# A change to a kernel

A Trainium2 kernel in raw Bass. Each change is traced through the code before it is run; then its result is given, and at the end why.

## The inputs

From the reference program:

~~~python
D_MODEL = 1024
BATCH = 1
SEQ = 1024
DEPTH = 2
DEC_BATCH = 8
DEC_SEQ = 4
PAST_LEN = 1024
PAGE_SIZE = 128
N_MIXERS = 2
N_SWA_LAYERS = (DEPTH + 1) // 2
N_MLA_LAYERS = DEPTH // 2
SWA_HEADS = 16
SWA_KV_HEADS = 4
SWA_GROUP = SWA_HEADS // SWA_KV_HEADS
SWA_HEAD_DIM = 64
WINDOW = 128
SWA_BLOCK = WINDOW
MLA_HEADS = 16
MLA_Q_LORA = 384
MLA_KV_LORA = 256
MLA_NOPE = 64
MLA_ROPE = 32
MLA_V = 64
MLA_Q_BLOCK = 128
ROPE_THETA = 10000.0
N_GROUPS = 8
EXPERTS_PER_GROUP = 8
N_EXPERTS = N_GROUPS * EXPERTS_PER_GROUP
TOP_K = 2
D_EXPERT = 256
MOE_BLOCK = 128
RMS_EPS = 1e-6
NEG_INF = -1e30
kernel_name = 'hybrid_swa_mla_hmoe_step'
~~~

The reference program's inputs, by name, type and shape:

~~~text
x_prompt: float32 [1, 1024, 1024]
x_sample: float32 [8, 4, 1024]
cache_swa_k: float32 [1, 8, 128, 4, 64]
cache_swa_v: float32 [1, 8, 128, 4, 64]
cache_mla_latent: float32 [1, 80, 128, 256]
cache_mla_krope: float32 [1, 80, 128, 32]
page_table: int32 [8, 8]
norm_attn: float32 [2, 1024]
norm_ffn: float32 [2, 1024]
norm_final: float32 [1024]
swa_w_qkv: float32 [1, 1024, 1536]
swa_b_qkv: float32 [1, 1536]
swa_sinks: float32 [1, 16]
swa_w_o: float32 [1, 1024, 1024]
swa_b_o: float32 [1, 1024]
mla_w_dqkv: float32 [1, 1024, 672]
mla_norm_q: float32 [1, 384]
mla_norm_kv: float32 [1, 256]
mla_w_uq: float32 [1, 384, 1536]
mla_w_uk: float32 [1, 256, 16, 64]
mla_w_uv: float32 [1, 256, 16, 64]
mla_w_o: float32 [1, 1024, 1024]
moe_w_group: float32 [2, 1024, 8]
moe_b_group: float32 [2, 8]
moe_w_expert: float32 [2, 1024, 64]
moe_b_expert: float32 [2, 64]
moe_w_gate: float32 [2, 64, 1024, 256]
moe_w_up: float32 [2, 64, 1024, 256]
moe_w_down: float32 [2, 64, 256, 1024]
~~~

## The kernel

This version passes the check below. Parts that the changes do not touch are left out, as marked.

~~~python
from contextlib import ExitStack
import numpy as np
import concourse.bass as bass
from concourse import mybir
F32 = mybir.dt.float32
I32 = mybir.dt.int32
ACT = mybir.ActivationFunctionType
ALU = mybir.AluOpType
AX = mybir.AxisListType
P = 128
D = 1024
SEQ = 1024
NB = 8
NT = 4
NS = NB * NT
PT = SEQ // P
TILES = PT + 1
ROWS = TILES * P
KC = D // P
HEADS = 16
KVH = 4
GRP = HEADS // KVH
HD = 64
WIN = 128
QKV = (HEADS + 2 * KVH) * HD
KVW = KVH * HD
QL = 384
KVL = 256
NOPE = 64
ROPE = 32
QD = NOPE + ROPE
DQ = QL + KVL + ROPE
PAGE = 128
PAGES = 8
NG = 8
EPG = 8
NE = NG * EPG
DE = 256
HALF = P // 2
EPAIRS = NE // 2
MAXOV = 32
OVPAIRS = MAXOV // 2
NCOL = EPAIRS + OVPAIRS
RING = 3
EPS = 1e-6
NEG = -1e30
SLOPES = [2.0 ** (-8.0 * h / HEADS) for h in range(1, HEADS + 1)]
PAD_ROW = 4096
def shape_constants():
    q = np.arange(P)[:, None]
    k = np.arange(2 * WIN)[None, :]
    dist = q + WIN - k
    ok = (dist >= 0) & (dist < WIN)
    swap = lambda a: np.roll(a, WIN, axis=1)
    later = np.where(ok, -dist, NEG)
    first = np.where(ok & (k >= WIN), -dist, NEG)
    sb = np.zeros((P, WIN + NT))
    for g in range(KVH):
        for j in range(GRP):
            for t in range(NT):
# ... lines 61 to 67 stand in the diff
    inv = np.power(np.float32(10000.0), -np.arange(ROPE // 2, dtype=np.float32) * np.float32(2.0) / np.float32(ROPE))
    ang = (pos[:, :, None] * inv.astype(np.float32)).astype(np.float32).astype(np.float64)
    rope = np.stack([np.cos(ang), np.sin(ang)], axis=2)
    valid = np.ones((P, TILES))
    valid[NS:, PT] = 0.0
    aid = (np.arange(TILES)[None, :] * P + q) * 2.0 + 1.0
    f = lambda a: np.ascontiguousarray(a, dtype=np.float32)
    return {
        "c_ident": f(np.eye(P)),
        "c_before": f(np.arange(P)[:, None] < np.arange(P)[None, :]),
        "c_iota": f(np.broadcast_to(np.arange(P), (P, P))),
# ... lines 79 to 85 stand in the diff
        "c_rank": f(np.broadcast_to(EPG - np.arange(EPG), (P, EPG))),
    }
def over_tiles(eng, body):
    body(0, 0, False)
    body(1, 1, False)
    with eng.Fori(2, PT - 1, 2) as t:
        body(t, 0, False)
        body(t + 1, 1, False)
    body(PT, 0, True)
def nth(t, s):
    return (t - s + 2) * 8
def wait_if(eng, sem, n):
    if not isinstance(n, int) or n > 0:
        eng.wait_ge(sem, n)
def wait_apart(eng, sem, n, passed):
    eng.wait_ge(sem, n)
    eng.sem_inc(passed, 1)
class Chain:
    def __init__(self, eng, sem, per_tile=0):
        self.eng, self.sem, self.per_tile, self.base, self.n = eng, sem, per_tile, 0, 0
    def tile(self, t):
        self.base, self.n = t * self.per_tile, 0
    def link(self, ins):
        self.n += 1
        ins.then_inc(self.sem, 1)
        self.eng.wait_ge(self.sem, self.base + self.n)
# ... lines 112 to 115 left out
class Phase:
# ... lines 117 to 123 left out
    def sb(self, name, shape, dt=F32):
        return self.stack.enter_context(self.nc.sbuf_tensor(self.tag + name, shape, dt))
    def ps(self, name, shape, dt=F32):
        return self.stack.enter_context(self.nc.psum_tensor(self.tag + name, shape, dt))
    def sem(self, name):
        self.taken.append(self.nc.alloc_semaphore(self.tag + name))
        return self.taken[-1]
    def sems(self, name, n):
        return [self.sem(f"{name}{i}") for i in range(n)]
def setup_phase(nc, io, dram, cst):
    with ExitStack() as stack:
        c = Phase(nc, stack, "s_")
        zeros = c.sb("zeros", [P, 2 * D])
        loaded, zeroed, stored = c.sem("loaded"), c.sem("zeroed"), c.sem("stored")
        block = stack.enter_context(nc.Block())
        @block.sync
        def _(eng):
            names = ["ident", "before", "iota", "causal", "rope", "valid", "aid", "rank"]
# ... lines 142 to 145 left out
        def _(eng):
            eng.wait_ge(zeroed, 1)
            pad = P - NS
            y = dram["expert_rows"].rearrange("(t k) d -> t (k d)", k=2)
            eng.dma_start(y[SEQ + NS:ROWS, :], zeros[0:pad, :]).then_inc(stored, 16)
            eng.dma_start(dram["x0"][NS:P, :], zeros[0:pad, 0:D]).then_inc(stored, 16)
            eng.dma_start(dram["x0"][0:NS, :], io["x_sample"].rearrange("b t d -> (b t) d")).then_inc(stored, 16)
# ... lines 153 to 157 left out
def swa_attention_phase(nc, io, dram, cst, space, outer):
    ident = cst["ident"]
    oT_all = space["oT"]
    PAIRS = HEADS // 2
    NU = PAIRS * PT
    with ExitStack() as stack:
        c = Phase(nc, stack, "a_")
        gain = c.sb("gain", [P, D])
        bias = c.sb("bias", [P, QKV])
# ... lines 167 to 173 left out
        ps_s = c.ps("ps_s", [P, 2, 2, 512])
        ps_p = c.ps("ps_p", [P, 4, P])
        ps_o = c.ps("ps_o", [P, 4, P])
        with ExitStack() as inner:
# ... lines 178 to 190 left out
            pT = c.sb("pT", [P, 2, 2, 2, 2, P])
            nm, den, tmp, esink = (c.sb(n, [P, HEADS]) for n in ("nm", "den", "tmp", "esink"))
            rdw = c.sb("rdw", [P, 2, 8, HD])
            rdB = c.sb("rdB", [P, 2, 4, P])
            w_in, small_in = c.sems("w_in", 3), c.sem("small_in")
            x_in = c.sems("x_in", 2)
            sq_done, ms_done, rms_done, h_done = (c.sem(n) for n in ("sq_done", "ms_done", "rms_done", "h_done"))
            t_made, t_done = c.sem("t_made"), c.sem("t_done")
            qkv_made, q_done, kv_done, klast_done = c.sem("qkv_made"), c.sem("q_done"), c.sem("kv_done"), c.sem("klast_done")
            s_made, s_done, p_done = c.sem("s_made"), c.sem("s_done"), c.sem("p_done")
            pT_made, pT_done, o_made, o_done = (c.sem(n) for n in ("pT_made", "pT_done", "o_made", "o_done"))
            es_in, es_done, rden_done = c.sem("es_in"), c.sem("es_done"), c.sem("rden_done")
            chain, kv_out = c.sem("chain"), c.sem("kv_out")
# ... lines 204 to 214 left out
            def _(eng):
# ... lines 216 to 218 left out
                for n in (2, 0, 1):
                    for k in range(0, KC, 2):
                        cols = slice(512 * n, 512 * n + 512)
                        eng.dma_start(w[:, k:k + 2, cols], wv[:, k:k + 2, cols]).then_inc(w_in[n], 16)
                    if n == 2:
                        eng.dma_start(x[:, 1, :], xp[1]).then_inc(x_in[1], 16)
                for t in range(2, TILES):
                    eng.wait_ge(h_done, t - 1)
                    eng.dma_start(x[:, t % 2, :], xp[t] if t < PT else dram["x0"][:]).then_inc(x_in[t % 2], 16)
# ... lines 228 to 233 left out
            def _(eng):
                eng.dma_start(gain[:], io["norm_attn"][0:1, :].partition_broadcast(P)).then_inc(small_in, 16)
                eng.dma_start(bias[:], io["swa_b_qkv"].partition_broadcast(P)).then_inc(small_in, 16)
                eng.dma_start(sink[:], io["swa_sinks"].partition_broadcast(P)).then_inc(small_in, 16)
                eng.dma_start(dist[:], io["c_swa_dist"]).then_inc(small_in, 16)
# ... lines 239 to 245 left out
                def turned(key, t):
                    eng.wait_ge(t_made, rounds[key, t] + 1)
                    src = ps_t[:].rearrange("p (c j) -> p c j", c=4)
# ... lines 249 to 258 left out
                def exps(m):
# ... lines 260 to 264 left out
                    for j in range(2):
                        hh = 2 * i + j
                        eng.activation(p[:, m % 2, j, :], s[:, m % 2, j, :], ACT.Exp,
                                       bias=nm[:, hh:hh + 1], accum_out=den[:, hh:hh + 1]).then_inc(p_done, 1)
# ... lines 269 to 416 left out
            def _(eng):
# ... lines 418 to 483 left out
                def turn(m):
                    eng.wait_ge(p_done, 2 * m + 2)
                    wait_if(eng, pT_done, m)
                    for j in range(2):
                        for b in range(2):
                            ins = eng.transpose(ps_p[:, 2 * j + b, :], p[:, m % 2, j, WIN * b:WIN * b + WIN], ident[:])
                    ins.then_inc(pT_made, 1)
# ... lines 491 to 549 left out
def swa_sample_attention(nc, io, dram, cst, oT_all, w_o, stack, q, klast, v, sink, ps_t, ps_q, ps_s, ps_p, ps_o):
    ident = cst["ident"]
    NK = WIN + NT
    with ExitStack() as inner:
# ... lines 554 to 557 left out
        bias = c.sb("bias", [P, NK])
# ... lines 559 to 562 left out
        nm, den, es, rden = (c.sb(n, [P, NB]) for n in ("nm", "den", "es", "rden"))
        pT = c.sb("pT", [P, NB, P])
        pnT = c.sb("pnT", [NT, NB, P])
# ... lines 566 to 568 left out
        s_made, s_added, chain, exped = c.sem("s_made"), c.sem("s_added"), c.sem("chain"), c.sem("exped")
        block = inner.enter_context(nc.Block())
        @block.sync
        def _(eng):
# ... lines 573 to 582 left out
            for n in range(2):
                for k in range(0, KC, 2):
                    cols = slice(512 * n, 512 * n + 512)
# ... lines 586 to 589 left out
        def _(eng):
            eng.wait_ge(cleared, 1)
            for g in range(KVH):
                for j in range(GRP):
                    r = 32 * g + NT * j
                    src = io["swa_sinks"][0:1, GRP * g + j:GRP * g + j + 1].partition_broadcast(NT)
# ... lines 596 to 603 left out
        def _(eng):
# ... lines 605 to 611 left out
            for g in range(KVH):
                src = ps_o[0:HD].rearrange("p a j -> p (a j)").rearrange("p (g j b t) -> p g j b t", g=KVH, j=GRP, b=NB)
# ... lines 614 to 616 left out
            src = ps_p[0:HD, 0, :].rearrange("p (g b t) -> p g b t", g=KVH, b=NB)
# ... lines 618 to 645 left out
            for cc in range(HEADS // 2):
                src = ps_o[:].rearrange("p a j -> p (a j)")[:, 0:KC * NS].rearrange("p (g b c t) -> p g c b t", g=KVH, b=NB, c=2)
                eng.tensor_copy(oT_all[:, cc, SEQ:SEQ + NS].rearrange("p (b t) -> p b t", b=NB), src[:, cc // 2, cc % 2]).then_inc(copied, 1)
        @block.tensor
        def _(eng):
# ... lines 651 to 666 left out
            for b in range(NB):
                bank = (ps_s[:, 0, 0, :], ps_s[:, 0, 1, :], ps_s[:, 1, 0, :])[b // 3]
# ... lines 669 to 683 left out
            flat = ps_o[:].rearrange("p a j -> p (a j)")
            for g in range(KVH):
                for b in range(NB):
                    at = (g * NB + b) * 2 * NT
# ... lines 688 to 694 left out
def tail_phase(nc, io, dram, cst, layer, space, lg, gates, loaded):
    ident = cst["ident"]
    T = TILES
    ORDER = [0, PT] + list(range(1, PT))
    oT_all, xr, w_o, misc = space["oT"], space["xr"], space["w_o"], space["misc"]
# ... lines 700 to 704 left out
    with ExitStack() as stack:
# ... lines 706 to 737 left out
        cols = c.sb("cols", [P, 2, EPAIRS])
# ... lines 739 to 754 left out
        w_in, small_in, wiped = c.sems("w_in", 2), c.sem("small_in"), c.sem("wiped")
# ... lines 756 to 762 left out
        (xT_made, xT_done, gu_made, act_done, h_done, hT_made, hT_done, y_made, y0_done, y1_done, ov_in, ov_made, over_done) = (
            c.sem(n) for n in ("xT_made", "xT_done", "gu_made", "act_done", "h_done", "hT_made", "hT_done",
                               "y_made", "y0_done", "y1_done", "ov_in", "ov_made", "over_done"))
# ... lines 766 to 769 left out
        NSMALL = 6 if layer == 0 else 5
# ... lines 771 to 1190 left out
        def _(eng):
# ... lines 1192 to 1259 left out
            def turn(k):
                eng.wait_ge(xg_in[k % 3], 16 * (k // 3) + 16)
                if k:
                    eng.wait_ge(xT_done, k)
                for i in range(KC):
                    ins = eng.transpose(ps_x[:, P * i:P * i + P], xg[:, k % 3, i::KC], ident[:])
                ins.then_inc(xT_made, 1)
# ... lines 1267 to 1337 left out
def mla_projection_phase(nc, io, dram, cst, gates, cT, krT, c_sample, w_uv):
    ident = cst["ident"]
    with ExitStack() as stack:
# ... lines 1341 to 1364 left out
        w_in, wq_in, wv_in, small_in = c.sem("w_in"), c.sem("wq_in"), c.sem("wv_in"), c.sem("small_in")
# ... lines 1366 to 1581 left out
def mla_prompt_phase(nc, io, dram, cst, cT, krT, oT_all, w_uv):
    GROUPS = ((7, 0, 6, 1), (5, 2, 4, 3))
    PLACE = {6: 0, 7: 1, 0: 2, 1: 3, 2: 0, 3: 1, 4: 2, 5: 3}
    UNITS = [(g, n, s) for g in range(2) for n in GROUPS[g] for s in range(2)]
    NU = len(UNITS)
    PAIRS = HEADS // 2
    RD_AT, KEYS_AT = (9, 1), 11
    ident = cst["ident"]
    SC = float(QD) ** -0.5
# ... lines 1591 to 1604 left out
    with ExitStack() as stack:
# ... lines 1606 to 1611 left out
        pT = [c.sb("pT0", [P, 2, 20, P]), c.sb("pT1", [P, 2, 24, P])]
        nm = c.sb("nm", [P, 2, NU])
        den = c.sb("den", [P, 2, 4, 2])
        rden = c.sb("rden", [P, 2, 4, 2])
        rdw = c.sb("rdw", [P, 2, 4, 2, HD])
        rdB = c.sb("rdB", [P, 2, 512])
        ps_s = c.ps("ps_s", [P, 2, SEQ])
        ps_p = c.ps("ps_p", [P, SEQ])
        ps_o = c.ps("ps_o", [P, 2, 512])
        wk_in, rot_in = c.sem("wk_in"), c.sem("rot_in")
        q_in = c.sems("q_in", 2)
        (v_made, v_done, kn_made, kn_done, s_made, nm_done, p_done, pT_made, pT_done, rden_done, rd_made, rd_done, chain) = (
            c.sem(n) for n in ("v_made", "v_done", "kn_made", "kn_done", "s_made", "nm_done", "p_done", "pT_made",
                               "pT_done", "rden_done", "rd_made", "rd_done", "chain"))
        o_made, o_done = c.sems("o_made", 2), c.sems("o_done", 2)
# ... lines 1627 to 1638 left out
        def _(eng):
# ... lines 1640 to 1645 left out
            def exps(m):
# ... lines 1647 to 1653 left out
                eng.activation(p[:, m % 2, 0:width], ps_s[:, m % 2, 0:width], ACT.Exp, bias=nm[:, 1, m % NU:m % NU + 1], scale=SC,
                               accum_out=den[:, g, PLACE[n], s:s + 1]).then_inc(p_done, 1)
# ... lines 1656 to 1662 left out
            def recips_out(r):
# ... lines 1664 to 1666 left out
                eng.copy(rdB[:, r % 2, :], ps_p[:, 0:512]).then_inc(rd_done, 1)
# ... lines 1668 to 1682 left out
        def _(eng):
            ch = Chain(eng, chain)
            def keys_out(cc):
                eng.wait_ge(kn_made, cc + 1)
                eng.tensor_copy(kT[0:NOPE, cc % 2, 1, :], ps_p[NOPE:P, :]).then_inc(kn_done, 1)
            def probs_out(m):
# ... lines 1689 to 1691 left out
                eng.wait_ge(pT_made, m + 1)
                wait_if(eng, o_made[g], m // NU)
                eng.tensor_copy(pT[g][:, s, blocks(n), :], ps_p[:, 0:P * n + P].rearrange("p (t j) -> p t j", j=P)).then_inc(pT_done, 1)
            def recips(r):
                eng.wait_ge(p_done, 8 * r + 8)
                wait_if(eng, rd_made, r - 1)
                ch.link(eng.reciprocal(rden[:, r % 2], den[:, r % 2]))
                eng.tensor_copy(rdw[:, r % 2], rden[:, r % 2].unsqueeze(3).to_broadcast([P, 4, 2, HD])).then_inc(rden_done, 1)
            def rows_out(r):
                cc, g = r // 2, r % 2
                eng.wait_ge(rd_done, r + 1)
                eng.wait_ge(o_made[g], cc + 1)
                if g:
                    eng.tensor_tensor(oT_all[:, cc, 2 * P:6 * P], ps_o[:, 1, :], rdB[:, 1, :], ALU.mult).then_inc(o_done[1], 1)
                else:
                    ch.link(eng.tensor_tensor(oT_all[:, cc, 6 * P:SEQ], ps_o[:, 0, 0:2 * P], rdB[:, 0, 0:2 * P], ALU.mult))
                    eng.tensor_tensor(oT_all[:, cc, 0:2 * P], ps_o[:, 0, 2 * P:], rdB[:, 0, 2 * P:], ALU.mult).then_inc(o_done[0], 1)
            keys_out(0)
            for m in range(NU * PAIRS):
# ... lines 1711 to 1713 left out
                eng.wait_ge(s_made, m + 1)
                ch.link(eng.tensor_tensor(ps_s[:, m % 2, P * n:width], ps_s[:, m % 2, P * n:width], cst["causal"][:], ALU.add))
                ch.link(eng.tensor_reduce(nm[:, 0, u:u + 1], ps_s[:, m % 2, 0:width], AX.X, ALU.max, negate=True))
                eng.tensor_scalar(nm[:, 1, u:u + 1], nm[:, 0, u:u + 1], SC, None, ALU.mult).then_inc(nm_done, 1)
# ... lines 1718 to 1731 left out
        def _(eng):
# ... lines 1733 to 1746 left out
            def scores(m):
# ... lines 1748 to 1752 left out
                if m >= 2:
                    eng.wait_ge(p_done, m - 1)
                for a in range(0, P * (n + 1), 512):
                    b = min(a + 512, P * (n + 1))
                    ins = eng.matmul(ps_s[:, m % 2, a:b], qT[:, cc % 2, s, P * n:P * n + P], kT[:, cc % 2, s, a:b], start=True, stop=True)
                ins.then_inc(s_made, 1)
            def turn(m):
                g, n, s = UNITS[m % NU]
                eng.wait_ge(p_done, m + 1)
                for t in range(n + 1):
                    ins = eng.transpose(ps_p[:, P * t:P * t + P], p[:, m % 2, P * t:P * t + P], ident[:])
                ins.then_inc(pT_made, 1)
            def recips_turn(r):
                eng.wait_ge(rden_done, r + 1)
                for i in range(4):
                    ins = eng.transpose(ps_p[:, P * i:P * i + P], rdw[:, r % 2, i].rearrange("p s d -> p (s d)"), ident[:])
                ins.then_inc(rd_made, 1)
            def values(r, i):
                cc, g = r // 2, r % 2
                if i == 0:
                    eng.wait_ge(pT_done, 8 * r + 8)
                    wait_if(eng, o_done[g], cc)
                steps = products(g)
                t = {0: (0, 1, 2, 4, 5, 6), 1: (0, 1, 2, 3, 4, 5)}[g][i]
                for n, (a, b, at, start, stop) in enumerate(steps[i]):
                    key = t
                    if g == 0:
                        key = a // 2 if a < 16 else (a - 16) // 2
                    for s in range(2):
                        h0 = HD * (2 * cc + s)
                        ins = eng.matmul(ps_o[HD * s:HD * s + HD, g, P * at:P * (at + b - a)], v[:, key, h0:h0 + HD],
                                         pT[g][:, s, a:b, :], start=start, stop=stop)
                if i == 5:
                    ins.then_inc(o_made[g], 1)
# ... lines 1787 to 1792 left out
            for m in range(NU * PAIRS):
# ... lines 1794 to 1799 left out
                    if r >= 0 and u % 8 < 6:
                        values(r, u % 8)
                    if m + 2 < NU * PAIRS:
                        scores(m + 2)
                    if after_keys:
                        eng.wait_ge(kn_done, 2 * cc + 4)
                    if after_rd:
                        eng.wait_ge(rd_done, 2 * cc + 1 if u == RD_AT[0] + 1 else 2 * cc)
                eng.wait_ge(pT_done, m)
                turn(m)
                if not special:
                    if m + 2 < NU * PAIRS:
                        scores(m + 2)
                    if r >= 0 and u % 8 < 6:
                        values(r, u % 8)
                if u == RD_AT[0] or (u == RD_AT[1] and cc):
                    eng.wait_ge(pT_done, m + 1)
                    recips_turn(r)
                if u == KEYS_AT and cc + 1 < PAIRS:
                    eng.wait_ge(pT_done, m + 1)
                    keys(cc + 1)
            eng.wait_ge(pT_done, NU * PAIRS)
            recips_turn(2 * PAIRS - 1)
# ... lines 1823 to 2014 stand in the diff
    with ExitStack() as stack:
        c = Phase(nc, stack, "f_")
        gain = c.sb("gain", [P, D])
        x = c.sb("x", [P, 2, D])
        yr = c.sb("yr", [P, 2, 2, D])
        out = c.sb("out", [P, 2, D])
        junk = c.sb("junk", [P, D])
        ss, ms, rms, rstd = (c.sb(n, [P, 2, 1]) for n in ("ss", "ms", "rms", "rstd"))
        small_in, chain = c.sem("small_in"), c.sem("chain")
        x_in, stored = c.sems("x_in", 2), c.sems("stored", 2)
        x3_done, sq_done, ms_done, rms_done, y_done = (c.sem(n) for n in ("x3_done", "sq_done", "ms_done", "rms_done", "y_done"))
        block = stack.enter_context(nc.Block())
        rows = dram["x_ffn"].rearrange("(t p) d -> t p d", p=P)
        ys = dram["expert_rows"].rearrange("(t p k) d -> t p k d", p=P, k=2)
        prompt = io["o_y_prompt"][0].rearrange("(t p) d -> t p d", p=P)
        @block.sync
        def _(eng):
            def body(t, sl, last):
                wait_if(eng, y_done, t - 1)
                eng.dma_start(x[:, sl, :], rows[t]).then_inc(x_in[sl], 16)
                eng.dma_start(yr[:, sl], ys[t]).then_inc(x_in[sl], 16)
            over_tiles(eng, body)
        @block.scalar
        def _(eng):
            eng.dma_start(gain[:], io["norm_final"].rearrange("(a d) -> a d", a=1).partition_broadcast(P)).then_inc(small_in, 16)
            def body(t, sl, last):
                eng.wait_ge(x3_done, t + 1)
                wait_if(eng, sq_done, t)
                eng.activation(junk[:], x[:, sl, :], ACT.Square, accum_out=ss[:, sl, :]).then_inc(sq_done, 1)
                eng.wait_ge(ms_done, t + 1)
                eng.activation(rms[:, sl, :], ms[:, sl, :], ACT.Sqrt).then_inc(rms_done, 1)
                eng.wait_ge(y_done, t + 1)
                if last:
                    eng.dma_start(io["o_y_sample"].rearrange("b t d -> (b t) d"), out[0:NS, sl, :]).then_inc(stored[sl], 16)
# ... lines 2049 to 2054 left out
        def _(eng):
            ch = Chain(eng, chain, 2)
            eng.wait_ge(small_in, 16)
            def body(t, sl, last):
# ... lines 2059 to 2070 left out
                eng.scalar_tensor_tensor(out=out[:, sl, :], in0=x[:, sl, :], scalar=rstd[:, sl, :], in1=gain[:],
                                         op0=ALU.mult, op1=ALU.mult).then_inc(y_done, 1)
            over_tiles(eng, body)
OUTPUTS = [
    ("o_y_prompt", (1, SEQ, D)), ("o_y_sample", (NB, NT, D)),
    ("o_swa_k_prompt", (1, 1, WIN, KVH, HD)), ("o_swa_v_prompt", (1, 1, WIN, KVH, HD)),
    ("o_swa_k_sample", (1, NB, WIN, KVH, HD)), ("o_swa_v_sample", (1, NB, WIN, KVH, HD)),
    ("o_mla_latent_prompt", (1, 1, SEQ, KVL)), ("o_mla_krope_prompt", (1, 1, SEQ, ROPE)),
    ("o_mla_latent_sample", (1, NB, NT, KVL)), ("o_mla_krope_sample", (1, NB, NT, ROPE)),
]
def reserve_rows(nc, outer, layer):
    right = lambda n, sh: outer.enter_context(nc.sbuf_tensor(n, sh, F32, side="right"))
    return {"oT": right(f"oT_all{layer}", [P, KC, ROWS])}
# ... lines 2084 to 2090 left out
def build(nc, io):
    dram = {
        "x0": nc.dram_tensor("x0", (P, D), F32).ap(),
        "x_attn": nc.dram_tensor("x_attn", (ROWS, D), F32).ap(),
        "x_ffn": nc.dram_tensor("x_ffn", (ROWS, D), F32).ap(),
        "normed": nc.dram_tensor("normed", (ROWS, D), F32).ap(),
        "expert_rows": nc.dram_tensor("expert_rows", (2 * ROWS, D), F32).ap(),
        "q_heads": nc.dram_tensor("q_heads", (HEADS, QD, ROWS), F32).ap(),
        "o_sample": nc.dram_tensor("o_sample", (NB, NT, HEADS, HD), F32).ap(),
    }
    with ExitStack() as stack:
        c = Phase(nc, stack, "")
        cst = {
            "ident": c.sb("ident", [P, P]), "before": c.sb("before", [P, P]), "iota": c.sb("iota", [P, P]),
# ... lines 2105 to 2111 left out
        for layer in range(2):
            with ExitStack() as outer:
# ... lines 2114 to 2116 left out
                else:
                    with ExitStack() as lat:
                        a = lambda n, sh: lat.enter_context(nc.sbuf_tensor(n, sh, F32))
                        cT, krT, c_sample = a("cT", [P, 2, ROWS]), a("krT", [QD, ROWS]), a("c_sample", [NS, KVL])
                        w_uv = a("w_uv", [P, 2, HEADS * HD])
# ... lines 2122 to 2140 left out
    io = {}
    for name, a in arrays.items():
        io[name] = nc.dram_tensor(name, a.shape, mybir.dt.from_np(a.dtype), kind="ExternalInput").ap()
    for name, shape in OUTPUTS:
        io[name] = nc.dram_tensor(name, shape, F32, kind="ExternalOutput").ap()
# ... lines 2146 to 2148 left out
~~~

## The check

Each version is built for the chip and then run in the instruction-level simulator with its race detector on. The run must end, and the outputs must be finite and agree with the reference within bounds. A version can fail by a data race, a semaphore race, a deadlock, NaN or inf, wrong values, a read of memory that it has not written, or a refusal by the build. The simulator fills memory that was never written with NaN and refuses most reads of bytes that still belong to an earlier tile. The race detector takes semaphore waits and drains, with what follows from them, as order. Queue order serves between TensorE's matmuls and transposes, except in the row-tile case below; on another engine it does not order a compute instruction's write after an earlier compute instruction's read, whatever the distance. It also counts as data races, when nothing orders them, two engines on one PSUM bank and 32-partition quadrant, reads included; two matmuls from different row tiles of one tiling mode into one bank and quadrant; and two Pool instructions in which different Q7 cores both read or both write the same 16 partitions, the cores being counted from each operand's start partition. A wait on an engine's compute instruction covers its earlier compute instructions. Most reads of SBUF or PSUM bytes last written under another tensor's name are refused, padding included.

## Change 1, to the kernel above

~~~diff
--- before.py
+++ after.py
@@ -61,7 +61,9 @@
                 dd = WIN + t - np.arange(WIN + NT)
                 sb[32 * g + 4 * j + t] = np.where((dd >= 0) & (dd < WIN), -SLOPES[GRP * g + j] * dd, NEG)
     causal = np.where(np.arange(P)[None, :] <= q, 0.0, NEG)
-    scausal = np.where(np.arange(NT)[None, :] <= (np.arange(HEADS * NT) % NT)[:, None], 0.0, NEG)
+    row, key = np.arange(P)[:, None, None], np.arange(NS)[None, None, :]
+    owner = 2 * np.arange(NB // 2)[None, :, None] + row // (HEADS * NT)
+    smask = np.where((key // NT == owner) & (key % NT <= row % NT), 0.0, NEG)
     pos = np.zeros((TILES, P), np.float32)
     pos[:PT] = np.arange(SEQ).reshape(PT, P)
     pos[PT, :NS] = SEQ + np.arange(NS) % NT
@@ -79,7 +81,7 @@
         "c_swa_dist": f(np.stack([swap(first), later, swap(later)], axis=1)),
         "c_swa_sample_bias": f(sb),
         "c_causal": f(causal),
-        "c_sample_causal": f(scausal),
+        "c_sample_mask": f(smask),
         "c_rope": f(rope.transpose(1, 0, 2, 3)),
         "c_valid": f(valid),
         "c_aid": f(aid),
@@ -1823,192 +1825,232 @@
             for i in range(6):
                 values(2 * PAIRS - 1, i)
 def mla_sample_phase(nc, io, dram, cst, cT, krT, c_sample, oT_all, w_uv):
+    TURNED = 10
+    BY_DVE = (4, 5)
+    BP = NB // 2
     ident = cst["ident"]
     SC = float(QD) ** -0.5
     R = HEADS * NT
+    def scalar_groups(m):
+        return m // TURNED * (TURNED - 2) + len([g for g in range(m % TURNED) if g not in BY_DVE])
+    def vector_groups(m):
+        return m - scalar_groups(m)
     with ExitStack() as stack:
         c = Phase(nc, stack, "g_")
         table = c.sb("table", [1, NB * PAGES], I32)
-        cp = c.sb("cp", [P, 3, PAGES, KVL])
-        rp = c.sb("rp", [P, 3, PAGES, ROPE])
+        cp = c.sb("cp", [P, 4, PAGES, KVL])
+        rp = c.sb("rp", [P, 2, PAGES, QD])
         w_uk = c.sb("w_uk", [P, 2, HEADS * NOPE])
-        w_ukT = c.sb("w_ukT", [NOPE, HEADS, 2, P])
-        qn = c.sb("qn", [NOPE, HEADS, NS])
-        qr = c.sb("qr", [ROPE, HEADS, NS])
-        qrb = c.sb("qrb", [ROPE, NB, HEADS, NT])
-        krn = c.sb("krn", [ROPE, NS])
+        w_ukT = c.sb("w_ukT", [P, HEADS // 2, 2, P])
+        qn = c.sb("qn", [P, HEADS // 2, NS])
+        qr = c.sb("qr", [QD, HEADS, NS])
+        qrb = c.sb("qrb", [QD, NB, HEADS, NT])
         qlat = c.sb("qlat", [P, 2, NB, HEADS, NT])
-        cn = c.sb("cn", [NT, NB, KVL])
         cpT = c.sb("cpT", [P, 2, 2, SEQ])
-        rpT = c.sb("rpT", [ROPE, SEQ])
-        causal = c.sb("causal", [R, NT])
-        p = c.sb("p", [R, SEQ + NT])
-        sn = c.sb("sn", [R, NT])
-        nm, den, rden = (c.sb(n, [R, 3]) for n in ("nm", "den", "rden"))
-        pT = c.sb("pT", [P, PAGES, R])
-        pnT = c.sb("pnT", [NT, R])
-        ol = c.sb("ol", [R, KVL])
+        rpT = c.sb("rpT", [QD, SEQ])
+        mask = c.sb("mask", [P, BP, NS])
+        p = c.sb("p", [P, SEQ + NS])
+        sn = c.sb("sn", [P, NS])
+        nm, den, rden = (c.sb(n, [P, 3]) for n in ("nm", "den", "rden"))
+        pT = c.sb("pT", [P, PAGES, P])
+        pnT = c.sb("pnT", [NS, P])
+        ol = c.sb("ol", [P, KVL])
         olT = c.sb("olT", [P, 2, HEADS, NB, NT])
-        ps_a = c.ps("ps_a", [P, D])
+        ps_a = c.ps("ps_a", [P, 2, 512])
         ps_s = c.ps("ps_s", [P, SEQ])
+        ps_p = c.ps("ps_p", [P, SEQ])
         ps_n = c.ps("ps_n", [P, 512])
-        ps_p = c.ps("ps_p", [P, 512])
         ps_o = c.ps("ps_o", [P, 512])
-        ps_u = c.ps("ps_u", [P, 512])
-        table_in, small_in, page_in = c.sem("table_in"), c.sem("small_in"), c.sems("page_in", 3)
-        (wT_made, wT_done, ql_made, ql_done, cT_made, cT_done, s_made, sn_done, p_done, pT_made, pT_done, o_made, o_done, oT_made,
-         oT_done, y_made, y_done, chain, den_done) = (c.sem(n) for n in (
-             "wT_made", "wT_done", "ql_made", "ql_done", "cT_made", "cT_done", "s_made", "sn_done", "p_done", "pT_made", "pT_done",
-             "o_made", "o_done", "oT_made", "oT_done", "y_made", "y_done", "chain", "den_done"))
+        table_in, small_in, page_in = c.sem("table_in"), c.sem("small_in"), c.sems("page_in", 4)
+        (wT_made, wT0_done, wT1_done, ql_made, ql_done, t_made, tA_done, tD_done, s_made, sn_done, p_done, pT_made, pA_done, pD_done,
+         o_made, o_done, oT_made, oT_done, y_made, y_done, chain, den_done) = (c.sem(n) for n in (
+             "wT_made", "wT0_done", "wT1_done", "ql_made", "ql_done", "t_made", "tA_done", "tD_done", "s_made", "sn_done", "p_done",
+             "pT_made", "pA_done", "pD_done", "o_made", "o_done", "oT_made", "oT_done", "y_made", "y_done", "chain", "den_done"))
+        NSMALL = 6
         block = stack.enter_context(nc.Block())
         @block.sync
         def _(eng):
             eng.dma_start(table[:], io["page_table"].rearrange("b (x n) -> x (b n)", x=1)).then_inc(table_in, 16)
             eng.wait_ge(table_in, 16)
             for b in range(NB):
-                if b >= 3:
-                    eng.wait_ge(o_made, b - 2)
+                if b >= 4:
+                    eng.wait_ge(o_made, (b - 4) // 2 + 1)
                 for n in range(PAGES):
                     i = b * PAGES + n
                     page = eng.value_load(table[0:1, i:i + 1], min_val=0, max_val=io["cache_mla_latent"].shape[1] - 1)
-                    eng.dma_start(cp[:, b % 3, n, :], io["cache_mla_latent"][0][page]).then_inc(page_in[b % 3], 16)
-                    eng.dma_start(rp[:, b % 3, n, :], io["cache_mla_krope"][0][page]).then_inc(page_in[b % 3], 16)
+                    eng.dma_start(cp[:, b % 4, n, :], io["cache_mla_latent"][0][page]).then_inc(page_in[b % 4], 16)
+                    eng.dma_start(rp[:, b // 2 % 2, n, NOPE * (b % 2):NOPE * (b % 2) + ROPE], io["cache_mla_krope"][0][page]).then_inc(page_in[b % 4], 16)
         @block.scalar
         def _(eng):
             eng.dma_start(w_uk[:], io["mla_w_uk"][0].rearrange("(c p) h d -> p c (h d)", p=P)).then_inc(small_in, 16)
-            eng.dma_start(qn[:], dram["q_heads"][:, 0:NOPE, SEQ:SEQ + NS].rearrange("h d r -> d h r")).then_inc(small_in, 16)
-            eng.dma_start(qr[:], dram["q_heads"][:, NOPE:QD, SEQ:SEQ + NS].rearrange("h d r -> d h r")).then_inc(small_in, 16)
-            eng.dma_start(causal[:], io["c_sample_causal"]).then_inc(small_in, 16)
-            eng.dma_start(krn[:], krT[NOPE:QD, SEQ:SEQ + NS]).then_inc(small_in, 16)
-            for b in range(NB):
-                eng.dma_start(cn[:, b, :], c_sample[NT * b:NT * b + NT, :]).then_inc(small_in, 16)
-            def latents_out(b):
-                for k in range(4):
-                    eng.wait_ge(cT_made, 5 * b + k + 1)
-                    eng.copy(cpT[:, b % 2, :, 256 * k:256 * k + 256],
-                             (ps_a[:, 0:512] if k % 2 == 0 else ps_a[:, 512:]).rearrange("p (c j) -> p c j", c=2)).then_inc(cT_done, 1)
-            latents_out(0)
-            for b in range(NB):
-                if b + 1 < NB:
-                    latents_out(b + 1)
-                eng.wait_ge(sn_done, b + 1)
-                if b:
-                    eng.wait_ge(pT_made, b)
-                    eng.wait_ge(den_done, b)
-                eng.activation(p[:, 0:SEQ], ps_s[0:R, :], ACT.Exp, bias=nm[:, 2:3], scale=SC, accum_out=den[:, 0:1]).then_inc(p_done, 1)
+            for s in range(2):
+                eng.dma_start(qn[NOPE * s:NOPE * s + NOPE], dram["q_heads"][s::2, 0:NOPE, SEQ:SEQ + NS].rearrange("h d r -> d h r")).then_inc(small_in, 16)
+                eng.dma_start(qr[NOPE * s:NOPE * s + ROPE], dram["q_heads"][:, NOPE:QD, SEQ:SEQ + NS].rearrange("h d r -> d h r")).then_inc(small_in, 16)
+            eng.dma_start(mask[:], io["c_sample_mask"]).then_inc(small_in, 16)
+            def latents_out(i, groups):
+                for g in groups:
+                    j, k = g // 6, (g - 6 if g >= 6 else g)
+                    eng.wait_ge(t_made, TURNED * i + g + 1)
+                    eng.copy(cpT[:, j, :, 256 * k:256 * k + 256], ps_a[:, g % 2, :].rearrange("p (c j) -> p c j", c=2)).then_inc(tA_done, 1)
+            eng.wait_ge(wT_made, 2)
+            eng.copy(w_ukT[:, 4:8].rearrange("p h c j -> p (h c j)"), ps_p[:]).then_inc(wT1_done, 1)
+            latents_out(0, (0, 1, 2, 3, 6, 7, 8, 9))
+            for i in range(BP):
+                if i + 1 < BP:
+                    latents_out(i + 1, (0, 1, 2, 3))
+                eng.wait_ge(sn_done, i + 1)
+                if i:
+                    eng.wait_ge(pT_made, 2 * i)
+                    eng.wait_ge(den_done, i)
+                eng.activation(p[:, 0:SEQ], ps_s[:], ACT.Exp, bias=nm[:, 2:3], scale=SC, accum_out=den[:, 0:1]).then_inc(p_done, 1)
                 eng.activation(p[:, SEQ:], sn[:], ACT.Exp, bias=nm[:, 2:3], scale=SC, accum_out=den[:, 1:2]).then_inc(p_done, 1)
+                eng.wait_ge(pT_made, 2 * i + 1)
+                wait_if(eng, o_made, i)
+                eng.copy(pT[:, 0:4, :].rearrange("p a r -> p (a r)"), ps_p[:, 0:512]).then_inc(pA_done, 1)
+                if i + 1 < BP:
+                    latents_out(i + 1, (6, 7, 8, 9))
         @block.vector
         def _(eng):
             ch = Chain(eng, chain)
             ch.link(eng.memset(oT_all[:, :, SEQ + NS:], 0.0))
-            eng.wait_ge(small_in, 16 * (5 + NB))
-            ch.link(eng.tensor_copy(qrb[:].rearrange("p b h t -> p h b t"), qr[:].rearrange("p h (b t) -> p h b t", b=NB)))
-            for r in range(4):
-                eng.wait_ge(wT_made, r + 1)
-                eng.tensor_copy(w_ukT[:, 4 * r:4 * r + 4].rearrange("p h c j -> p (h c j)"), ps_a[0:NOPE, :]).then_inc(wT_done, 1)
+            ch.link(eng.memset(rp[:, :, :, ROPE:NOPE], 0.0))
+            eng.wait_ge(wT_made, 1)
+            eng.tensor_copy(w_ukT[:, 0:4].rearrange("p h c j -> p (h c j)"), ps_a[:].rearrange("p a b -> p (a b)")).then_inc(wT0_done, 1)
+            for s in range(2):
+                r = slice(NOPE * s, NOPE * s + ROPE)
+                ch.link(eng.tensor_copy(qrb[r].rearrange("p b h t -> p h b t"), qr[r].rearrange("p h (b t) -> p h b t", b=NB)))
+            eng.wait_ge(ql_made, 1)
             for k in range(2):
-                eng.wait_ge(ql_made, 1)
-                for b in range(NB):
-                    src = ps_s[:, 512 * k:512 * k + 512].rearrange("p (h b t) -> p h b t", h=HEADS, b=NB)[:, :, b, :]
-                    ch.link(eng.tensor_copy(qlat[:, k, b], src))
+                for s in range(2):
+                    src = ps_s[:, 512 * s + 256 * k:512 * s + 256 * k + 256].rearrange("p (c b t) -> p c b t", c=HEADS // 2, b=NB)
+                    ch.link(eng.tensor_copy(qlat[:, k].rearrange("p b (c s) t -> p s c b t", s=2)[:, s], src))
             eng.sem_inc(ql_done, 1)
-            for b in range(NB):
-                eng.wait_ge(cT_made, 5 * b + 5)
-                for half, bank in enumerate((ps_n, ps_u)):
-                    eng.tensor_copy(rpT[:, 512 * half:512 * half + 512], bank[0:ROPE, :]).then_inc(cT_done, 1)
-                eng.wait_ge(s_made, b + 1)
-                ch.link(eng.tensor_tensor(sn[:], ps_n[0:R, 0:NT], causal[:], ALU.add))
-                ch.link(eng.tensor_reduce(nm[:, 0:1], ps_s[0:R, :], AX.X, ALU.max, negate=True))
+            def rope_out(i):
+                for half in range(2):
+                    eng.wait_ge(t_made, TURNED * i + 5 + half)
+                    eng.tensor_copy(rpT[:, 512 * half:512 * half + 512], ps_a[0:QD, half, :]).then_inc(tD_done, 1)
+            rope_out(0)
+            for i in range(BP):
+                eng.wait_ge(s_made, i + 1)
+                ch.link(eng.tensor_tensor(sn[:], ps_n[:, 0:NS], mask[:, i], ALU.add))
+                ch.link(eng.tensor_reduce(nm[:, 0:1], ps_s[:], AX.X, ALU.max, negate=True))
                 ch.link(eng.tensor_reduce(nm[:, 1:2], sn[:], AX.X, ALU.max, negate=True))
-                ch.link(eng.tensor_tensor(nm[:, 2:3], nm[:, 0:1], nm[:, 1:2], ALU.min))
-                ch.link(eng.tensor_scalar(nm[:, 2:3], nm[:, 2:3], SC, None, ALU.mult))
+                ch.link(eng.tensor_scalar(nm[:, 2:3], nm[:, 0:1], nm[:, 1:2], SC, ALU.min, ALU.mult))
                 eng.sem_inc(sn_done, 1)
-                eng.wait_ge(p_done, 2 * b + 2)
+                if i + 1 < BP:
+                    rope_out(i + 1)
+                eng.wait_ge(p_done, 2 * i + 2)
                 ch.link(eng.tensor_tensor(rden[:, 0:1], den[:, 0:1], den[:, 1:2], ALU.add))
                 ch.link(eng.reciprocal(rden[:, 1:2], rden[:, 0:1]))
                 eng.sem_inc(den_done, 1)
-                eng.wait_ge(pT_made, b + 1)
-                eng.tensor_copy(pT[:].rearrange("p a r -> p (a r)"), ps_p[:]).then_inc(pT_done, 1)
-                eng.tensor_copy(pnT[:], ps_n[0:NT, 0:R]).then_inc(pT_done, 1)
-                eng.wait_ge(o_made, b + 1)
-                eng.tensor_scalar(ol[:], ps_o[0:R, 0:KVL], rden[:, 1:2], None, ALU.mult).then_inc(o_done, 1)
-                eng.wait_ge(oT_made, b + 1)
+                eng.wait_ge(pT_made, 2 * i + 2)
+                eng.tensor_copy(pT[:, 4:8, :].rearrange("p a r -> p (a r)"), ps_p[:, 512:]).then_inc(pD_done, 1)
+                eng.tensor_copy(pnT[:], ps_n[0:NS, P:2 * P]).then_inc(pD_done, 1)
+                eng.wait_ge(o_made, i + 1)
+                eng.tensor_scalar(ol[:], ps_o[:, 0:KVL], rden[:, 1:2], None, ALU.mult).then_inc(o_done, 1)
+                eng.wait_ge(oT_made, i + 1)
                 for k in range(2):
-                    eng.tensor_copy(olT[:, k, :, b, :], ps_u[:, R * k:R * k + R].rearrange("p (h t) -> p h t", h=HEADS)).then_inc(oT_done, 1)
+                    eng.tensor_copy(olT[:, k, :, 2 * i:2 * i + 2, :].rearrange("p h j t -> p j h t"),
+                                    ps_n[:, 256 + P * k:256 + P * k + P].rearrange("p (j h t) -> p j h t", j=2, h=HEADS)).then_inc(oT_done, 1)
             eng.wait_ge(y_made, 1)
-            eng.tensor_copy(oT_all[:, :, SEQ:SEQ + NS], ps_a[:, 0:HEADS // 2 * NS].rearrange("p (c r) -> p c r", r=NS)).then_inc(y_done, 1)
+            eng.tensor_copy(oT_all[:, :, SEQ:SEQ + NS], ps_p[:, 0:HEADS // 2 * NS].rearrange("p (c r) -> p c r", r=NS)).then_inc(y_done, 1)
         @block.tensor
         def _(eng):
-            eng.wait_ge(small_in, 16 * (5 + NB))
-            for r in range(4):
-                if r:
-                    eng.wait_ge(wT_done, r)
+            eng.wait_ge(small_in, 16 * NSMALL)
+            for half, bank in enumerate((ps_a[:].rearrange("p a b -> p (a b)"), ps_p)):
                 for i in range(4):
                     for k in range(2):
-                        hh = 4 * r + i
-                        ins = eng.transpose(ps_a[0:NOPE, (2 * i + k) * P:(2 * i + k + 1) * P], w_uk[:, k, NOPE * hh:NOPE * hh + NOPE], ident[:])
+                        cc = 4 * half + i
+                        ins = eng.transpose(bank[:, (2 * i + k) * P:(2 * i + k + 1) * P], w_uk[:, k, P * cc:P * cc + P], ident[:])
                 ins.then_inc(wT_made, 1)
-            eng.wait_ge(wT_done, 4)
-            for hh in range(HEADS):
+            eng.wait_ge(wT0_done, 1)
+            for cc in range(HEADS // 2):
+                if cc == 4:
+                    eng.wait_ge(wT1_done, 1)
                 for k in range(2):
-                    ins = eng.matmul(ps_s[:, 512 * k + NS * hh:512 * k + NS * hh + NS], w_ukT[:, hh, k, :], qn[:, hh, :], start=True, stop=True)
+                    for s in range(2):
+                        r = slice(NOPE * s, NOPE * s + NOPE)
+                        at = 512 * s + 256 * k + NS * cc
+                        ins = eng.matmul(ps_s[:, at:at + NS], w_ukT[r, cc, k, :], qn[r, cc, :], start=True, stop=True)
             ins.then_inc(ql_made, 1)
+            def pages(i):
+                for b in (2 * i, 2 * i + 1):
+                    eng.wait_ge(page_in[b % 4], 16 * 2 * PAGES * (b // 4 + 1))
+            def turn(i, groups):
+                for g in groups:
+                    m = TURNED * i + g
+                    if m >= 2:
+                        if (m - 2) % TURNED in BY_DVE:
+                            eng.wait_ge(tD_done, vector_groups(m - 1))
+                        else:
+                            eng.wait_ge(tA_done, scalar_groups(m - 1))
+                    if g in BY_DVE:
+                        for n in range(4):
+                            ins = eng.transpose(ps_a[0:QD, g % 2, P * n:P * n + P], rp[:, i % 2, 4 * (g - 4) + n, :], ident[:])
+                    else:
+                        j, k = g // 6, (g - 6 if g >= 6 else g)
+                        for half in range(2):
+                            for n in range(2):
+                                ins = eng.transpose(ps_a[:, g % 2, 256 * half + P * n:256 * half + P * n + P],
+                                                    cp[:, (2 * i + j) % 4, 2 * k + n, P * half:P * half + P], ident[:])
+                    ins.then_inc(t_made, 1)
+            pages(0)
+            turn(0, range(TURNED))
             eng.wait_ge(ql_done, 1)
-            def latents_turn(b):
-                sl = b % 3
-                eng.wait_ge(page_in[sl], 16 * 2 * PAGES * (b // 3 + 1))
-                for k in range(4):
-                    if b or k >= 2:
-                        eng.wait_ge(cT_done, 6 * b + k - 1 if k >= 2 else 6 * b)
-                    bank = ps_a[:, 0:512] if k % 2 == 0 else ps_a[:, 512:]
-                    for half in range(2):
-                        for n in range(2):
-                            ins = eng.transpose(bank[:, 256 * half + P * n:256 * half + P * n + P], cp[:, sl, 2 * k + n, P * half:P * half + P], ident[:])
-                    ins.then_inc(cT_made, 1)
-            latents_turn(0)
-            for b in range(NB):
-                sl = b % 3
-                if b:
-                    eng.wait_ge(pT_done, 2 * b)
-                    eng.wait_ge(oT_done, 2 * b)
-                for n in range(PAGES):
-                    bank = ps_n if n < 4 else ps_u
-                    ins = eng.transpose(bank[0:ROPE, P * (n % 4):P * (n % 4) + P], rp[:, sl, n, :], ident[:])
-                ins.then_inc(cT_made, 1)
-                eng.wait_ge(cT_done, 6 * b + 6)
-                lhs = [qlat[:, k, b].rearrange("p h t -> p (h t)") for k in range(2)] + [qrb[:, b].rearrange("p h t -> p (h t)")]
+            for i in range(BP):
+                eng.wait_ge(tA_done, (TURNED - 2) * (i + 1))
+                eng.wait_ge(tD_done, 2 * (i + 1))
+                flat = lambda ap: ap.rearrange("p h t -> p (h t)")
                 for half in range(2):
                     cols = slice(512 * half, 512 * half + 512)
-                    for k, rhs in enumerate((cpT[:, b % 2, 0, cols], cpT[:, b % 2, 1, cols], rpT[:, cols])):
-                        eng.matmul(ps_s[0:R, cols], lhs[k], rhs, start=k == 0, stop=k == 2)
-                new = slice(SEQ + NT * b, SEQ + NT * b + NT)
-                for k, rhs in enumerate((cT[:, 0, new], cT[:, 1, new], krn[:, NT * b:NT * b + NT])):
-                    ins = eng.matmul(ps_n[0:R, 0:NT], lhs[k], rhs, start=k == 0, stop=k == 2)
+                    for k in range(3):
+                        for j in range(2):
+                            b, r = 2 * i + j, slice(NOPE * j, NOPE * j + ROPE)
+                            lhs, rhs = (flat(qlat[:, k, b]), cpT[:, j, k, cols]) if k < 2 else (flat(qrb[r, b]), rpT[r, cols])
+                            eng.matmul(ps_s[R * j:R * j + R, cols], lhs, rhs, start=k == 0, stop=k == 2)
+                wait_if(eng, oT_done, 2 * i)
+                for k in range(3):
+                    for j in range(2):
+                        b = 2 * i + j
+                        if k < 2:
+                            lhs, rhs = flat(qlat[:, k, b]), cT[:, k, SEQ:SEQ + NS]
+                        else:
+                            lhs, rhs = flat(qrb[NOPE:QD, b]), krT[NOPE:QD, SEQ:SEQ + NS]
+                        ins = eng.matmul(ps_n[R * j:R * j + R, 0:NS], lhs, rhs, start=k == 0, stop=k == 2)
                 ins.then_inc(s_made, 1)
-                if b + 1 < NB:
-                    latents_turn(b + 1)
-                eng.wait_ge(p_done, 2 * b + 2)
+                if i + 1 < BP:
+                    pages(i + 1)
+                    turn(i + 1, range(6))
+                eng.wait_ge(p_done, 2 * i + 2)
                 for n in range(PAGES):
-                    eng.transpose(ps_p[:, R * n:R * n + R], p[:, P * n:P * n + P], ident[0:R, 0:R])
-                ins = eng.transpose(ps_n[0:NT, 0:R], p[:, SEQ:], ident[0:R, 0:R])
+                    ins = eng.transpose(ps_p[:, P * n:P * n + P], p[:, P * n:P * n + P], ident[:])
+                    if n == 3:
+                        ins.then_inc(pT_made, 1)
+                ins = eng.transpose(ps_n[0:NS, P:2 * P], p[:, SEQ:], ident[:])
                 ins.then_inc(pT_made, 1)
-                eng.wait_ge(pT_done, 2 * b + 2)
-                if b:
-                    eng.wait_ge(o_done, b)
+                if i + 1 < BP:
+                    turn(i + 1, (6, 7))
+                eng.wait_ge(pA_done, i + 1)
+                eng.wait_ge(pD_done, 2 * i + 2)
+                wait_if(eng, o_done, i)
                 for n in range(PAGES):
-                    eng.matmul(ps_o[0:R, 0:KVL], pT[:, n, :], cp[:, sl, n, :], start=n == 0, stop=False)
-                ins = eng.matmul(ps_o[0:R, 0:KVL], pnT[:], cn[:, b, :], start=False, stop=True)
+                    for j in range(2):
+                        eng.matmul(ps_o[R * j:R * j + R, 0:KVL], pT[:, n, R * j:R * j + R], cp[:, (2 * i + j) % 4, n, :], start=n == 0, stop=False)
+                for j in range(2):
+                    ins = eng.matmul(ps_o[R * j:R * j + R, 0:KVL], pnT[:, R * j:R * j + R], c_sample[:], start=False, stop=True)
                 ins.then_inc(o_made, 1)
-                eng.wait_ge(o_done, b + 1)
+                if i + 1 < BP:
+                    turn(i + 1, (8, 9))
+                eng.wait_ge(o_done, i + 1)
                 for k in range(2):
-                    ins = eng.transpose(ps_u[:, R * k:R * k + R], ol[:, P * k:P * k + P], ident[0:R, 0:R])
+                    ins = eng.transpose(ps_n[:, 256 + P * k:256 + P * k + P], ol[:, P * k:P * k + P], ident[:])
                 ins.then_inc(oT_made, 1)
-            eng.wait_ge(oT_done, 2 * NB)
+            eng.wait_ge(oT_done, 2 * BP)
             for cc in range(HEADS // 2):
                 for k in range(2):
                     for s in range(2):
                         hh = 2 * cc + s
-                        ins = eng.matmul(ps_a[HD * s:HD * s + HD, NS * cc:NS * cc + NS], w_uv[:, k, HD * hh:HD * hh + HD],
+                        ins = eng.matmul(ps_p[HD * s:HD * s + HD, NS * cc:NS * cc + NS], w_uv[:, k, HD * hh:HD * hh + HD],
                                          olT[:, k, hh].rearrange("p b t -> p (b t)"), start=k == 0, stop=k == 1)
             ins.then_inc(y_made, 1)
 def final_phase(nc, io, dram, cst, gates):
~~~

### Trace

1. The hunks.
- Constants: `scausal` becomes `smask`, shape [128, 4, 32], input `c_sample_mask`.
- Buffers: `cp` gets 4 slots; `rp` becomes [P, 2, PAGES, 96]; `w_ukT` and `qn` pair heads on 128 partitions; `qr`, `qrb`, `rpT` get 96 partitions; `krn`, `cn`, `ps_u` go; `ps_a` [P,2,512], `ps_p` [P,1024]; new semaphores `wT0_done`, `wT1_done`, `t_made`, `tA_done`, `tD_done`, `pA_done`, `pD_done`; `NSMALL = 6`.
- Sync: the slot wait becomes `o_made >= (b-4)//2+1`; rope pages land in `rp[:, b//2%2, n, 64*(b%2):+32]`.
- Scalar: six loads, copies into `w_ukT[:, 4:8]`, `cpT[:, j]`, `pT[:, 0:4]`.
- Vector: memset of `rp[..., 32:64]`, `qrb` copies, `rope_out`, a fused `tensor_scalar`; the `small_in` wait goes.
- Tensor: paired `ql` matmuls, `turn` groups, scores and values for two batches at once.

2. Space and counts. PSUM banks: `ps_a` 2, `ps_s` 2, `ps_p` 2, `ps_n` 1, `ps_o` 1, which is 8 of 8. SBUF grows by about 8 KiB in `cp` and 3 KiB in `rp`, while `w_ukT` shrinks from 16 to 8 KiB and `cn` (8 KiB) goes. The scalar loads number 1 + 2·2 + 1 = 6, equal to `NSMALL`. The semaphore tuple has 22 names on both sides.

3. Removed `small_in` wait on the vector engine. Is `qr` read before it lands? The `qrb` copies follow `eng.wait_ge(wT_made, 1)`, and the tensor engine increments `wT_made` only after `wait_ge(small_in, 96)`. That also covers `mask`. The chain of waits closes it.

4. The `rp` memset. It writes columns 32:64; the DMAs write 0:32 and 64:96, so the bytes are disjoint. The transposes of groups 4 and 5 read all 96 columns. The memset is linked before the copy that increments `wT0_done`, and the tensor engine waits on `wT0_done` before `turn(0)`. All 96 columns are written under the name `rp`.

5. Slot reuse by the sync engine. For b=4 (`cp` slot 0, `rp` slot 0) the wait is `o_made >= 1`; pair 0's rope transposes and value matmuls precede that increment. For b=6 and 7 the wait is `o_made >= 2`; `rp` slot 1 was read in `turn(1)` during trip 0, and `cp` slots 2 and 3 in trip 1. `pages(2)` waits `page_in[0] >= 512`, and each b adds 16·16 = 256. The next DMAs on a slot start only after `pages` has passed the earlier value.

6. `turn` bank alternation. Group m uses bank `g % 2` and waits for group m−2. m=2: `scalar_groups(1)` = 1. m=6: `vector_groups(5)` = 5−4 = 1. m=8: `scalar_groups(7)` = 5, the count after groups 0,1,2,3,6. m=10: `scalar_groups(9)` = 7, group 8. m=16: `vector_groups(15)` = 15−12 = 3, group 14. m=39: `scalar_groups(38)` = 24+6 = 30, group 37. Group 0 follows `wT0_done`. The counts match.

7. `cpT` and `rpT` now hold one pair only. Are they overwritten while the scores read them? `latents_out(i+1)` and `rope_out(i+1)` wait on `t_made` values raised by transposes issued after `s_made` of pair i, and a wait on an engine's compute instruction covers its earlier compute instructions. The scores wait `tA_done >= 8(i+1)` and `tD_done >= 2(i+1)`, all ten groups.

8. Deadlock check for trip 0. Tensor `turn(1, range(6))` needs `tA_done` 7 to 12; scalar runs `latents_out(1, (0..3))` before `sn_done`, needing only `t_made` 11 to 14. Vector reaches `rope_out(1)` after `sn_done`; its `t_made` 15 and 16 need only `tA_done` 11 and 12. Groups 16 and 17 need `tD_done` 3 and 4, given before `p_done`. Groups 18 and 19 need `tA_done` 13 and 14, which scalar gives after `pA_done`; that needs `pT_made >= 1` only. No cycle appears.

9. `ps_p`, `ps_s`, `ps_n`. Scalar reads bank 0 of `ps_p` after `pT_made >= 2i+1` while the tensor engine writes bank 1; different banks. The next writes follow the `pA_done` and `pD_done` waits. `ps_s` is rewritten after the tensor engine's `p_done >= 2i+2` wait, which follows `sn_done`. In `ps_n` the `sn` read precedes the `pnT` transpose through `p_done`; the `oT` transposes follow `pD_done`; `wait_if(eng, oT_done, 2 * i)` guards the next scores. The vector write of `pT[:, 4:8]` follows `o_made >= i` from the previous trip. `ol` is rewritten after `oT_made`. Each has its wait.

10. Row tiles in the `ql` matmuls. s=0 reads partitions 0:64 and s=1 reads 64:128, two row tiles, both writing all 128 partitions. The column is `at = 512*s + ...`, so s=0 always writes bank 0 and s=1 bank 1. Each bank sees a single row tile.

11. Row tiles in the score matmuls. For k<2 the contraction is 128 rows, output partitions 0:64 or 64:128. For k=2, j=0 uses rows 0:32 into partitions 0:64, and j=1 uses rows 64:96 into partitions 64:128. These are different row tiles in one bank, but in quadrants 0–1 against 2–3. The check counts only one bank and quadrant. Across `half` the banks differ. For `ps_n`, both j use rows 64:96, one row tile. Across trips, each bank and quadrant of `ps_s` gets the same 32-row tile again. The 32-row matmul accumulates after a 128-row one, a different tiling mode. For j=1 and `ps_n` its row start is 64 against 0, which raises the question whether queue order fails "across row tiles". The Trainium skill, "PSUM — Partial Sum Buffer", states that matmuls start and complete in program order, and ties the collision to row tiles of one tiling mode; these differ in mode. The final value matmuls use rows 0:32 for both j.

12. Accumulation bits. j=0 and j=1 interleave `start=True` in one bank. The same page gives the zero region as the bank times the written quadrants, so 0:64 and 64:128 are independent. This holds for `ps_s`, `ps_n` and `ps_o`; the final `ps_p` matmuls use the same split, and k=0 and k=1 complete before the next cc.

13. Values. `qn[64s:]` holds heads `s::2`; transposing `w_uk[:, k, 128cc:+128]` puts head 2cc+s on partitions 64s. The `qlat` view `(c s)` gives h = 2c+s. `rpT` rows 0:32 hold the even batch and rows 64:96 the odd, matching `r`. Mask row = 64j + 4h + t, owner 2i+j, key batch `key // 4`, causal on t; foreign keys get NEG, so their probabilities are 0 against `c_sample[:]`. min(−max a, −max b)·SC equals the old two steps; both inputs start on partition 0. `olT` uses `(j h t)`, matching the transposed `ol`. The writers of `krT`, `cT` and `c_sample` are left out; the same ranges were read before. The handing of `c_sample_mask` into `io` is also left out.

14. Weighing. No step reached a fault. The riskiest new accesses are the k=2 score matmuls from rows 0:32 and 64:96 into one `ps_s` bank, closed by `ps_s[R * j:R * j + R, cols]`, which keeps them in separate quadrants, and the `ql` pair, closed by `at = 512 * s + ...`. The remaining risk is a row-tile race report at the change of tiling mode. The version is expected to pass.

Verdict before the run: it passes the check (chance of passing: 72 in 100).

### Result

The version passed the check. It also gave the right result on a Trainium2 chip.

## Why change 1 passed

A near version failed with a data race:

~~~text
PsumBankConflict: PSUM bank conflict (core 0): PE WRITE(g_ps_n) and the earlier DVE READ(g_ps_n) both use PSUM bank 6, partitions 0-31, and nothing orders them: the earlier instruction is DVE instruction #1707 and engine PE is only synchronized with DVE instructions through #1705.
Prior Instruction I-14118 : DVE TensorCopy out=[dt.float32@g_olT_set+512:[[1024, 128], [4, 2], [32, 16], [1, 4]]] in=[dt.float32@g_ps_n_set+384:[[512, 128], [1, 128]]]  update:S[g_oT_done]++1
[cut]
~~~

From that version to this one:

~~~diff
--- before.py
+++ after.py
@@ -2009,4 +2009,5 @@
                             lhs, rhs = (flat(qlat[:, k, b]), cpT[:, j, k, cols]) if k < 2 else (flat(qrb[r, b]), rpT[r, cols])
                             eng.matmul(ps_s[R * j:R * j + R, cols], lhs, rhs, start=k == 0, stop=k == 2)
+                wait_if(eng, oT_done, 2 * i)
                 for k in range(3):
                     for j in range(2):
@@ -2042,5 +2043,4 @@
                     turn(i + 1, (8, 9))
                 eng.wait_ge(o_done, i + 1)
-                wait_if(eng, oT_done, 2 * i)
                 for k in range(2):
                     ins = eng.transpose(ps_n[:, 256 + P * k:256 + P * k + P], ol[:, P * k:P * k + P], ident[:])
~~~

The tightest place is `ps_n`, one 2 KiB PSUM bank that now carries three things per trip: the new-key scores in `0:NS`, the `pnT` transpose in `P:2 * P`, and the `ol` transposes from column 256 on. The vector engine's two `olT` copies read that last region and raise `oT_done` to 2i+2. The next trip's first write into the bank is the matmul into `ps_n[R * j:R * j + R, 0:NS]`, and `wait_if(eng, oT_done, 2 * i)` stands just before it.

The near version held that wait back until the `ol` transposes. Its message shows a PE write to `g_ps_n` unordered against the vector copy into `g_olT` that reads from element 384, which is 256 + 128, the k=1 copy: bank 6, partitions 0-31. The write is likely that score matmul, since the later writes follow `p_done`, which follows `sn_done` and so the copies. The columns are disjoint, but the check counts two engines on one bank and quadrant. The Trainium skill, "PSUM — Partial Sum Buffer", agrees: disjoint columns of one bank and quadrant still collide, so PSUM is guarded by bank, not by address. Before the change these copies read `ps_u`, guarded by `eng.wait_ge(oT_done, 2 * b)` at the top of each trip.

The trace in hindsight. Step 9 decided it, naming `wait_if(eng, oT_done, 2 * i)` as guarding the next scores. Step 14 ranked other accesses as riskiest; the near version failed here.

Step 8 is true as quoted but incomplete: "Groups 18 and 19 need `tA_done` 13 and 14, which scalar gives after `pA_done`". Those counts, `scalar_groups(17)` = 13 and `scalar_groups(18)` = 14, come from `latents_out(1, (6, 7, 8, 9))`, which also waits for `t_made` 17 and 18, so "needs `pT_made >= 1` only" covers the `pA_done` copy alone. No cycle follows.

The pass settles step 11's doubt: the detector reported no row-tile race at the change of tiling mode. Step 13 rested on left-out writers of `krT`, `cT`, `c_sample`.

To carry over. When a change packs several regions into one PSUM bank, as `ps_n` here, find the first TensorE write into that bank and quadrant on the next trip, whatever its columns. Check that the wait for the previous trip's last vector or scalar read stands before that write, not merely before the write to the same columns.
